# Three-branch gated attention block with Strassen-style gate and output products

A Trainium2 kernel in Tile, and a series of changes to it. Each change is traced through the code, then its result is given.

The kernel projects the normalised input through `w_in` with operands split into high and low F32R parts, runs attention branches A, B and C, weights them with sigmoid gates and forms the output with a residual. In the late phase each `strassen` call computes seven block products in two passes of eight `Product` units: `FIRST` has four products, `SECOND` has three. Their sums live in pool `pl`, whose tags b0 to b3 have two PSUM banks each, and `ev` combines them into the quadrants c11, c12, c21 and c22 of the `R` tiles. `later` queues deferred work on a clock that `tick` moves by 0.5 after every third matmul. `manual_schedule` covers TensorE, VectorE, ScalarE and GpSimd, so each issues in code order, while dependencies between tiles bring the waits across engines.

## The inputs

The reference program's inputs, by name, type and shape:

~~~text
x: float32 [1, 512, 2048]
mem: float32 [1, 256, 2048]
norm_gain: float32 [1, 2048]
mem_norm_gain: float32 [1, 2048]
w_in: float32 [1, 2048, 12300]
b_forget: float32 [1, 12]
q_gain_a: float32 [1, 64]
k_gain_a: float32 [1, 64]
sinks_a: float32 [1, 12]
q_gain_b: float32 [1, 64]
k_gain_b: float32 [1, 64]
q_gain_c: float32 [1, 128]
k_gain_c: float32 [1, 128]
w_mem_kv: float32 [1, 2048, 1024]
w_branch_a: float32 [1, 768, 2048]
w_branch_b: float32 [1, 768, 2048]
w_branch_c: float32 [1, 512, 2048]
w_out: float32 [1, 2048, 2048]
~~~

## The kernel

This version passes the check below. Parts that the changes do not touch are left out, as marked.

~~~python
import heapq
import itertools
from contextlib import ExitStack
import numpy as np
import concourse.bass as bass
import concourse.tile as tile
from concourse import mybir
from concourse._compat import with_exitstack
from concourse.masks import make_identity
F32 = mybir.dt.float32
F32R = mybir.dt.float32r
AF = mybir.ActivationFunctionType
ALU = mybir.AluOpType
AX = mybir.AxisListType
PSUM = bass.MemoryType.PSUM
P = 128
D = 2048
S = 512
M = 256
KT = D // P
NT = S // P
EPS = 1e-6
NEG = -1e30
QA, KA, VA, ZA = 0, 768, 1024, 1280
QB, KB, VB, ZB, FB = 2048, 2816, 3584, 4352, 5120
QC, ZC, GATE = 5132, 5644, 6156
UK = 2
BOFF = (0, 512, 1024, 896)
BASES_B = ((15, 24, 35.5, 46, 54, 70.5), (15, 24, 34.5, 47, 58, 71.5))
BASES_A = (12, 19, 23.5, 37.5, 43, 48.5, 52, 69.5, 73.5, 78.5, 83, 89)
BASES_C = (10, 18, 26, 34)
STEPS_B = (-11, -8, -4, -2, 0, 1, 1.5, 2.5, 3, 5, 12, 12.5, 14, 15.5)
STEPS_A = (-6, -5, 0, -1.5, 6.5, 8, 11)
STEPS_C = (-7, -5, 0.5, 1, 6.5, 8, 11)
@with_exitstack
def tile_hybrid_block(ctx, tc, xT, x, memT, mem, ng, mng, w_in, b_forget, gqa, gka, sinks, gqb, gkb, gqc, gkc,
# ... lines 37 to 39 left out
    cp = ctx.enter_context(tc.tile_pool(name="cp", bufs=1))
    yp = ctx.enter_context(tc.tile_pool(name="yp", bufs=1))
    wp = ctx.enter_context(tc.tile_pool(name="wp", bufs=2))
    psp = tc.tile_pool(name="ps", bufs=1, space=PSUM)
    ps = psp.__enter__()
    def f32(ap):
        return ap.bitcast(F32)
    cp.tile([P, 96], F32, name="lead")
    ident = cp.tile([P, P], F32, name="ident")
    make_identity(nc, ident)
    ah = [cp.tile([P, UK, S], F32R, name=f"ah{i}", tag=f"ah{i}") for i in range(KT // UK)]
    al = [cp.tile([P, UK, S], F32R, name=f"al{i}", tag=f"al{i}") for i in range(KT // UK)]
    def place(n, name, dtype=F32):
        return yp.tile([P, 2, S], dtype, tag=f"ys{n}", name=name)
    ys = {}
    def ysv(br, i):
        if (br, i // 2) not in ys:
            ys[br, i // 2] = place({"B": 0, "A": 3, "C": 6}[br] + i // 2, f"ys{br}{i // 2}")
        return ys[br, i // 2][:, i % 2, :]
    rstdb = cp.tile([P, S], F32, name="rstdb")
    relt = cp.tile([P, 256], F32, name="relt")
    ngt = cp.tile([P, KT], F32, name="ngt")
    mngt = cp.tile([P, KT], F32, name="mngt")
    ac.dma_start(out=ngt, in_=ng)
    gains = {}
    mhalf = cp.tile([P, 8], F32, name="mhalf")
    po.memset(mhalf, -0.5)
    ac.activation(relt[:, :8], mhalf, AF.Exp)
    def late_constants():
# ... lines 69 to 73 left out
        for name, g, d in (("qa", gqa, 64), ("ka", gka, 64), ("qb", gqb, 64), ("kb", gkb, 64), ("qc", gqc, 128), ("kc", gkc, 128)):
            t = cp.tile([P, 1], F32, name=f"g_{name}")
            for o in range(0, P, d):
                sy.dma_start(out=t[o:o + d, :], in_=g)
            if name[0] == "q":
                t2 = cp.tile([P, 1], F32, name=f"gs_{name}")
# ... lines 80 to 83 left out
    nsink = cp.tile([P, 12], F32, name="nsink")
    bfor = cp.tile([P, 12], F32, name="bfor")
    rstds = cp.tile([P, 16], F32, name="rstds")
    rstd, rstd2, mrstd = rstds[:, 0:NT], rstds[:, NT:2 * NT], rstds[:, 2 * NT:2 * NT + 2]
    cq = cp.tile([P, NT, 12], F32, name="cq")
    cdram = nc.dram_tensor("c_rows", (12, S), F32, kind="Internal").ap()
    ysd = {n: nc.dram_tensor(f"ys_{n}", (k * P, S), F32, kind="Internal").ap() for n, k in (("A", 6), ("B", 6), ("C", 4))}
    gdr = [nc.dram_tensor(f"gates_{i}", (S, D), F32, kind="Internal").ap() for i in range(3)]
    ytd = nc.dram_tensor("y_T", (D, S), F32, kind="Internal").ap()
# ... lines 93 to 95 left out
    def at_slot(t, f):
        heapq.heappush(agenda, (t, next(seq), f))
    def later(dt, f):
        at_slot(clock[0] + dt, f)
    def tick():
        clock[0] += 0.5
        while agenda and agenda[0][0] <= clock[0]:
            heapq.heappop(agenda)[2]()
        for c in list(chains):
            c.advance()
    def flush():
        assert not chains
        while agenda:
            heapq.heappop(agenda)[2]()
    chains, chain_end = [], [0.0]
    free = {"T": 2, "P": 2, "PT": 1, "Q": 3, "KH": 3, "KL": 2, "bias": 2, "cb": 2}
    def release(*names):
        for n in names:
            free[n] += 1
    class Chain:
        def __init__(self, base, steps):
            self.base = base
            self.steps = list(steps)
            chains.append(self)
# ... lines 120 to 132 left out
    def w_tile(which, dtype=F32R):
        return wp.tile([P, 2, 512], dtype, tag=f"w{which}", name=f"w{which}{cnt[0]}")
# ... lines 135 to 146 left out
    def w_split(raw, n):
        h, l = w_tile("b"), w_tile("c")
        res = []
        for i in range(2):
            hi, lo = h[:, i, :], l[:, i, :]
            ac.copy(hi[:, :n], raw[:, i, :n])
            def low(i=i, hi=hi, lo=lo):
                ve.tensor_sub(lo[:, :n], raw[:, i, :n], f32(hi[:, :n]))
# ... lines 155 to 160 left out
    def psum_pj(name):
        return ps.tile([P, 512], F32, tag="pj", bufs=4, name=name)
    class Stream:
        def __init__(self):
            self.units = []
            self.fetched = 0
            self.next_load = 0
            self.raw, self.loaded = {}, {}
        def add(self, name, segs, kind, act, nkt, evac, pre=None):
            banks = {}
            nu = nkt if kind == "mem" else nkt // UK
            for u in range(nu):
                self.units.append((name, segs, kind, act, evac, pre, u, nu, banks))
        def fetch(self, i):
            while self.fetched <= min(i, len(self.units) - 1):
                name, segs, kind, act, evac, pre, u, nu, banks = self.units[self.fetched]
                self.raw[self.fetched] = weights(u * P if kind == "mem" else u * UK * P, segs, kind != "mem")
                self.fetched += 1
        def load(self, i):
            while self.next_load <= min(i, len(self.units) - 1):
                j = self.next_load
                name, segs, kind, act, evac, pre, u, nu, banks = self.units[j]
                if pre is not None and kind != "mem":
                    pre(u)
                if j == 0:
# ... lines 186 to 193 left out
        def run(self, i):
            self.load(i + 1)
            if i >= 8:
                self.fetch(i + 2)
            name, segs, kind, act, evac, pre, u, nu, banks = self.units[i]
            ws = self.loaded.pop(i)
            xh, xl = act(u)
# ... lines 201 to 208 left out
            for b, w, k, t in work:
                todo[b] = todo.get(b, 0) + 3
                if u == 0 and b not in banks:
                    banks[b] = psum_pj(f"{name}_{b}")
            fresh = set(banks) if u == 0 else set()
            seqs = []
            for b, w, k, t in work:
                hi, lo, n = ws[w]
                c = slice(t * P, (t + 1) * P)
                if kind == "chan":
                    pb = banks[b]
                    ops = [(hi[:, c], xh[:, k, :]), (hi[:, c], xl[:, k, :]), (lo[:, c], xh[:, k, :])]
                else:
                    pb = banks[b][:, :n]
                    ops = [(xh[:, k, c], hi[:, :n]), (xh[:, k, c], lo[:, :n]), (xl[:, k, c], hi[:, :n])]
                seqs.append([(b, pb, a, m) for a, m in ops])
# ... lines 225 to 227 left out
            for ops in seqs:
                for b, pb, a, m in ops:
                    todo[b] -= 1
                    pe.matmul(pb, a, m, start=b in fresh, stop=last and not todo[b])
                    fresh.discard(b)
                    done += 1
                    if last and not todo[b]:
                        evac(b, banks[b])
                    if done % 3 == 0:
                        tick()
    st = Stream()
    def act_x(u):
        return ah[u], al[u]
    tok = tc.tile_pool(name="tok", bufs=1)
    tokp = tok.__enter__()
    early = tc.tile_pool(name="early", bufs=1)
    earlyp = early.__enter__()
    acc = earlyp.tile([P, UK, S], F32, name="acc")
    def x_part(u, t, k):
        g = ngt[:, u * UK + k:u * UK + k + 1]
        ac.activation(ah[u][:, k, :], t[:, k, :], AF.Copy, scale=g)
        return lambda: ve.scalar_tensor_tensor(out=al[u][:, k, :], in0=t[:, k, :], scalar=g, in1=f32(ah[u][:, k, :]),
                                               op0=ALU.mult, op1=ALU.subtract)
    def first_unit(segs):
        (w, c0, n), = segs
        raw, h, l = w_tile("a", F32), w_tile("b"), w_tile("c")
        t = earlyp.tile([P, UK, S], F32, tag="xraw", bufs=3, name="xraw0")
# ... lines 255 to 267 left out
    def load_x(u):
        if u == 0:
            return
        t = earlyp.tile([P, UK, S], F32, tag="xraw", bufs=3, name=f"xraw{u}")
# ... lines 272 to 274 left out
        sq = earlyp.tile([P, UK, S], F32, tag="xsq", bufs=2, name=f"xsq{u}")
        def square():
            ac.activation(sq, t, AF.Square)
            po.tensor_tensor(acc, acc, sq, op=ALU.add)
        later(1.5, square)
    def x_norm():
        ones = earlyp.tile([P, 2], F32, name="ones")
# ... lines 282 to 286 left out
        v = earlyp.tile([P, NT], F32, name="v_x")
# ... lines 288 to 290 left out
    def x_rows():
        bb = earlyp.tile([P, NT, P], F32, name="rstd_cols")
        ve.tensor_copy(bb, rstd.unsqueeze(2).to_broadcast([P, NT, P]))
        rb = sbank("rstd_rows")
        for t in range(NT):
            pe.matmul(rb[:, t * P:(t + 1) * P], bb[:, t, :], ident, start=(t == 0), stop=(t == NT - 1))
        ve.tensor_copy(rstdb, rb)
    def power(out_ap, v, n):
        po.tensor_tensor(out_ap, v, mhalf[:, :n], op=ALU.pow)
    def mem_norm(t0):
        ss = earlyp.tile([P, 2, 2], F32, name="ss_m")
        def load(t, c):
            r = earlyp.tile([P, 1024], F32, tag="xtok", bufs=2, name=f"xt{t}{c}")
            sy.dma_start(out=r, in_=mem[t * P:(t + 1) * P, c * 1024:(c + 1) * 1024])
            later(10, lambda: ac.activation(r, r, AF.Square, accum_out=ss[:, t, c:c + 1]))
        def finish():
            v = earlyp.tile([P, 2], F32, name="v_m")
            ve.tensor_tensor(v, ss[:, :, 0], ss[:, :, 1], op=ALU.add)
            ve.tensor_scalar(v, v, 1.0 / D, EPS, op0=ALU.mult, op1=ALU.add)
            power(mrstd, v, 2)
# ... lines 311 to 313 left out
    def qk_tile(name, tag, n, bufs):
        return tokp.tile([P, NT, n], F32, tag=tag, bufs=bufs, name=name)
    def normalise(t, nh, hd, name, wait, bare=None):
        n = nh * hd
        r = cp.tile([P, 3, 8], F32, tag="nr", bufs=4, name=f"nr_{name}")
        ss, v, rs = (r[:, i, :nh] for i in range(3))
        tv = t.rearrange("p (h d) -> p h d", d=hd)
        def square():
            j = tokp.tile([P, 512], F32, tag="sc", bufs=2, name=f"sq_{name}")
            ac.activation(j[:, :n], t, AF.Square)
            later(1, lambda: mean(j))
        def mean(j):
            ve.tensor_reduce(ss, j[:, :n].rearrange("p (h d) -> p h d", d=hd), axis=AX.X, op=ALU.add)
            ve.tensor_scalar(v, ss, 1.0 / hd if bare is None else rstd2[:, bare:bare + 1], EPS, op0=ALU.mult, op1=ALU.add)
            power(rs, v, nh)
        def scale():
            if bare is not None:
                ve.tensor_scalar(rs, rs, rstd[:, bare:bare + 1], None, op0=ALU.mult)
            ve.tensor_tensor(tv, tv, rs.unsqueeze(2).to_broadcast([P, nh, hd]), op=ALU.mult)
# ... lines 333 to 336 left out
    def evac_qk(key, tag, n, hd, bufs, scale=rstd, nt=NT, after=None, wait=0.5):
        nh = n // hd
        state = {}
        def f(b, pb, c0=0):
            if after is not None:
                after(b, pb)
            if b == 0:
                state["t"] = tokp.tile([P, nt, n], F32, tag=tag, bufs=bufs, name=f"t_{key}")
            t = state["t"]
            if scale is None:
                ac.copy(t[:, b, :], pb[:, c0:c0 + n])
            else:
                ac.activation(t[:, b, :], pb[:, c0:c0 + n], AF.Copy, scale=scale[:, b:b + 1])
            normalise(t[:, b, :], nh, hd, f"{key}{b}", wait, b if scale is None else None)
            if b == nt - 1:
                toks[key] = t
        return f
    def evac_v(key, nh):
        state = {}
        def f(b, pb, c0=0):
            if b == 0:
                state["v"] = tokp.tile([P, NT, nh, P], F32R, tag="V", bufs=1, name=f"V_{key}")
# ... lines 359 to 367 left out
    fl = cp.tile([P, NT, 12], F32, name="fl")
    def evac_f(b, pb):
        ve.scalar_tensor_tensor(out=fl[:, b, :], in0=pb[:, 384:396], scalar=rstd[:, b:b + 1], in1=bfor,
                                op0=ALU.mult, op1=ALU.add)
        if b == NT - 1:
            later(5, forget)
    def forget():
        def T(n):
            return earlyp.tile([P, NT * 12], F32, name=f"f_{n}")
# ... lines 377 to 395 left out
    def forget_rows(lfv):
# ... lines 397 to 401 left out
        rows = earlyp.tile([12, S], F32, name="f_rows")
        ve.tensor_copy(rows, tp[:12, :])
        zero = earlyp.tile([12, S], F32, name="f_zero")
        po.memset(zero, 0.0)
        cr = earlyp.tile([12, S], F32, name="f_cum")
# ... lines 407 to 409 left out
    def forget_cols(cr):
        free["T"] -= 1
        later(1, lambda: release("T"))
        tq = tbank("f_tq")
        for t in range(NT):
            pe.transpose(tq[:, t * 12:(t + 1) * 12], cr[:, t * P:(t + 1) * P], ident[:12, :12])
        ve.tensor_copy(cq.rearrange("p t h -> p (t h)"), tq[:, :48])
# ... lines 417 to 419 left out
    def tbank(name):
        return ps.tile([P, 512], F32, tag="T", bufs=2, name=name)
    def sbank(name):
        return ps.tile([P, 512], F32, tag="S", bufs=2, name=name)
    def avbank(name):
        return ps.tile([P, 512], F32, tag="T", bufs=2, name=name)
    def heads_T(t, col, nt, name):
        tb = tbank(name)
        for k in range(nt):
            pe.transpose(tb[:, k * P:(k + 1) * P], t[:, k, col:col + P], ident)
        return tb
    def q_stack(tb, half, g, name, n=S):
        q = at.p.tile([P, S], F32R, tag="Q", bufs=3, name=name)
        r = slice(half * 64, half * 64 + 64)
        ac.activation(q[0:64, :], tb[r, :], AF.Copy, scale=g[r, :])
        later(1, lambda: ve.scalar_tensor_tensor(out=q[64:128, :], in0=tb[r, :], scalar=g[r, :], in1=f32(q[0:64, :]),
                                                 op0=ALU.mult, op1=ALU.subtract))
        return q
    def k_stack(tb, half, g, name):
        kh = at.p.tile([P, S], F32R, tag="KH", bufs=3, name=name)
# ... lines 440 to 447 left out
    def split(dst_hi, dst_lo, src):
        ac.copy(dst_hi, src)
        def low():
            ve.tensor_tensor(dst_lo, src, f32(dst_hi), op=ALU.subtract)
            release("T")
        later(0.5, low)
    def pv_out(av, dst, half, name):
        def copy():
            tmp = tokp.tile([P, 512], F32, tag="sc", bufs=2, name=name)
            ac.copy(tmp[0:64, :], av[64:128, :])
            later(1, lambda: add(tmp))
        def add(tmp):
            ve.tensor_tensor(dst, av[0:64, :], tmp[0:64, :], op=ALU.add)
            release("T")
        later(0.5, copy)
    def scores(dst, q, kh, kl, i, ks):
        qs = slice(i * P, (i + 1) * P)
        pe.matmul(dst, q[:, qs], kh[:, ks], start=True, stop=False)
        pe.matmul(dst, q[:, qs], kl[:, ks], start=False, stop=True)
    def scaled(p, den, i):
        ve.reciprocal(den[:, 4 + i:5 + i], den[:, i:i + 1])
        po.tensor_scalar(p, p, den[:, 4 + i:5 + i], None, op0=ALU.mult)
    def head_B(h, kv):
        s = {}
        def s1(i):
            q, kh, kl, v, hv, cb = kv()
            if i == 0:
                s["p"] = at.p.tile([P, 1280], F32, tag="P", bufs=2, name=f"pB{h}")
                s["den"] = cp.tile([P, 16], F32, tag="den", bufs=2, name=f"denB{h}")
# ... lines 477 to 489 left out
        def sb(i):
            n = (i + 1) * P
            bi = at.p.tile([P, S], F32, tag="bias", bufs=2, name=f"biB{h}_{i}")
            po.tensor_scalar(bi[:, :n], kv()[5][:, :n], -1.0, cq[:, i, h:h + 1], op0=ALU.mult, op1=ALU.add)
            po.affine_select(out=bi[:, i * P:n], in_=bi[:, i * P:n], pattern=[[-1, P]], compare_op=ALU.is_ge,
                             fill=NEG, base=0, channel_multiplier=1)
            s["b", i] = bi
        def s2(g):
            p = s["p"]
            if g == 0:
                s["hi"] = at.p.tile([P, 1280], F32R, tag="PH", bufs=1, name=f"phB{h}")
                s["lo"] = at.p.tile([P, 1280], F32R, tag="PL", bufs=1, name=f"plB{h}")
# ... lines 502 to 510 left out
        def s3():
            q, kh, kl, v, hv, cb = kv()
            av = avbank(f"avB{h}")
            for j in range(NT):
                n = S - j * P
                for w, t in enumerate((s["hi"], s["lo"])):
                    pe.matmul(av[:, j * P:], v[:, j, hv, :], t[:, BOFF[j]:BOFF[j] + n],
                              start=(j == 0 and w == 0), stop=(j == NT - 1 and w == 1))
            pv_out(av, ysv("B", h // 2)[(h % 2) * 64:(h % 2) * 64 + 64, :], h % 2, f"avsB{h}")
        def done():
            release("Q", "KH", "KL", *(["cb"] if h % 2 else []))
# ... lines 522 to 529 left out
    def head_A(h, kv):
        s = {}
        def s1(pr):
            q, kh, kl, v, hv = kv()
            if pr == 0:
                bi = s["bi"] = at.p.tile([P, S], F32, tag="bias", bufs=2, name=f"biA{h}")
                po.tensor_scalar(bi[:, :256], relt, -float(slopes[h]), None, op0=ALU.mult)
                p = at.p.tile([P, 1280], F32, tag="P", bufs=2, name=f"pA{h}")
                s["den"] = cp.tile([P, 16], F32, tag="den", bufs=2, name=f"denA{h}")
# ... lines 539 to 553 left out
        def s2(g):
            pv = s["p"]
            if g == 0:
                s["hi"] = at.p.tile([P, 1280], F32R, tag="PH", bufs=1, name=f"phA{h}")
                s["lo"] = at.p.tile([P, 1280], F32R, tag="PL", bufs=1, name=f"plA{h}")
# ... lines 559 to 568 left out
        def s3():
            q, kh, kl, v, hv = kv()
            av = avbank(f"avA{h}")
            for j in (0, 2, 1, 3):
                n = 256 if j < 3 else 128
                for w, t in enumerate((s["hi"], s["lo"])):
                    pe.matmul(av[:, j * P:j * P + n], v[:, j, hv, :], t[:, j * 256:j * 256 + n],
                              start=(j == 0 and w == 0), stop=(j == 3 and w == 1))
            pv_out(av, ysv("A", h // 2)[(h % 2) * 64:(h % 2) * 64 + 64, :], h % 2, f"avsA{h}")
        def done():
            release("Q", "bias", *(["KH", "KL"] if h % 3 == 2 else []))
# ... lines 580 to 582 left out
    def head_C(h, kv):
        s = {}
        def s1(pr):
            qh, ql, kh, kl, vh, vl = kv()
            if pr == 0:
                p = at.p.tile([P, 1280], F32, tag="P", bufs=2, name=f"pC{h}")
                s["den"] = cp.tile([P, 16], F32, tag="den", bufs=2, name=f"denC{h}")
# ... lines 590 to 604 left out
        def s2(j):
            pv = s["p"]
            if j == 0:
                s["hi"] = at.p.tile([P, 1280], F32R, tag="PH", bufs=1, name=f"phC{h}")
                s["lo"] = at.p.tile([P, 1280], F32R, tag="PL", bufs=1, name=f"plC{h}")
# ... lines 610 to 613 left out
        def s3():
# ... lines 615 to 623 left out
            y = ysv("C", h)
            later(1, lambda: ac.copy(y, av))
            later(1, lambda: release("T"))
        def done():
            release("Q", "Q", "KH", "KH")
# ... lines 629 to 631 left out
    def plan(bases, heads):
        t0 = clock[0]
        for base, steps in zip(bases, heads, strict=True):
            Chain(t0 + base, steps)
    def heads_B(part):
        cache = {}
        def prep(pr, which):
            if which == "q":
                cb = at.p.tile([P, 2, S], F32, tag="cb", bufs=2, name=f"cb{part}{pr}")
# ... lines 641 to 649 left out
        def mk(hl):
            def kv():
                q, k = cache[hl // 2, "q"][hl % 2], cache[hl // 2, "k"][hl % 2]
                return q, k[0], k[1], toks[f"vB{part}"], hl, cache[hl // 2, "c"][:, hl % 2, :]
            pre = [(STEPS_B[0], ["T", "Q", "Q", "cb"], lambda: prep(hl // 2, "q")),
                   (STEPS_B[1], ["T", "KH", "KH", "KL", "KL"], lambda: prep(hl // 2, "k"))] if hl % 2 == 0 else []
            return pre + head_B(part * 6 + hl, kv)
# ... lines 657 to 659 left out
        def prep_q(h):
            part, pr = h // 6, (h % 6) // 2
            tq = heads_T(toks[f"qA{part}"], pr * P, NT, f"tqA{h}")
            qc_[h // 2] = [q_stack(tq, e, gains["qa"], f"qA{h}{e}") for e in range(2)]
            later(1, lambda: release("T"))
        def prep_k(g):
            tk = heads_T(toks["kA"], (g // 2) * P, NT, f"tkA{g}")
            kc_[g] = k_stack(tk, g % 2, gains["ka"], f"kA{g}")
            later(1, lambda: release("T"))
        def mk(h):
            def kv():
                g = h // 3
                return qc_[h // 2][h % 2], kc_[g][0], kc_[g][1], toks["vA"], g
            pre = [(STEPS_A[0], ["T", "Q", "Q"], lambda: prep_q(h))] if h % 2 == 0 else []
            pre += [(STEPS_A[1], ["T", "KH", "KL"], lambda: prep_k(h // 3))] if h % 3 == 0 else []
            return pre + head_A(h, kv)
        return [mk(h) for h in range(12)]
    def heads_C():
        cache = {}
        def prep_q(h):
            tq = heads_T(toks[f"qC{h // 2}"], (h % 2) * P, NT, f"tqC{h}")
            qh = at.p.tile([P, S], F32R, tag="Q", bufs=3, name=f"qhC{h}")
            ql = at.p.tile([P, S], F32R, tag="Q", bufs=3, name=f"qlC{h}")
# ... lines 683 to 687 left out
        def prep_k(h):
            tk = heads_T(toks["mk"], h * P, 2, f"tkC{h}")
            kh = at.p.tile([P, S], F32R, tag="KH", bufs=3, name=f"khC{h}")
            kl = at.p.tile([P, S], F32R, tag="KH", bufs=3, name=f"klC{h}")
# ... lines 692 to 696 left out
        def mk(h):
            def kv():
                return cache["q", h] + cache["k", h] + toks["mv"]
            return [(STEPS_C[0], ["T", "Q", "Q"], lambda: prep_q(h)), (STEPS_C[1], ["T", "KH", "KH"], lambda: prep_k(h))] + head_C(h, kv)
        return [mk(h) for h in range(4)]
    def two(f, g, split_at):
        def e(b, pb):
            f(b, pb, 0)
            g(b, pb, split_at)
        return e
# ... lines 707 to 718 left out
    for part in range(2):
        st.add(f"qA{part}", [(w_in, QA + part * 384, 384)], "tok", act_x, KT, evac_qk(f"qA{part}", "tq", 384, 64, 2))
    st.add("kvA", [(w_in, KA, 512)], "tok", act_x, KT, two(evac_qk("kA", "tk", 256, 64, 1), evac_v("vA", 4), 256))
    n_p3 = len(st.units)
    mact = {}
    def load_m(k0):
        if k0 == 0:
            mem_acts(0)
        if k0 % 2 == 1 and k0 + 1 < KT:
            mem_acts((k0 + 1) // 2)
    def mem_acts(u):
        t = tokp.tile([P, 512], F32, tag="sc", bufs=2, name=f"mraw{u}")
# ... lines 731 to 735 left out
        def part(k):
            g = mngt[:, u * UK + k:u * UK + k + 1]
            ac.activation(h[:, k, :], tv[:, k, :], AF.Copy, scale=g)
            later(0.5, lambda: ve.scalar_tensor_tensor(out=l[:, k, :], in0=tv[:, k, :], scalar=g, in1=f32(h[:, k, :]),
                                                       op0=ALU.mult, op1=ALU.subtract))
# ... lines 741 to 747 left out
    def evac_m(b, pb):
# ... lines 749 to 752 left out
        if t == 0:
            mvs["v"] = tokp.tile([P, 2, 2, 512], F32R, tag="VC", bufs=1, name="V_C")
# ... lines 755 to 763 left out
    def evac_z(c):
        state, mul = {}, []
        def f(b, pb):
            br, i = zorder[2 * c + b // 2]
            e = b % 2
            ysv(br, i)
            y = ys[br, i // 2]
            if e == 0:
                state[b] = (at.p.tile([P, 2, S], F32, tag="cb", bufs=2, name=f"z{br}{i}") if c < 2
                            else place(b // 2, f"z{br}{i}"))
            z = state[b - e]
            ve.tensor_tensor(z[:, e, :], pb, rstdb, op=ALU.mult)
# ... lines 776 to 778 left out
            def last():
                ve.tensor_tensor(y, y, z, op=ALU.mult)
                sy.dma_start(out=ysd[br][i * P:(i + 2) * P, :].rearrange("(k p) n -> p k n", p=P), in_=y)
            mul.append((z, last))
            if b == 3:
# ... lines 784 to 787 left out
    def add_z(c):
        segs = [(w_in, zcol[br] + i * P, 2 * P) for br, i in zorder[2 * c:2 * c + 2]]
        st.add(f"z{c}", segs, "chan", act_x, KT, evac_z(c))
    add_z(0)
    st.add("mem", [(w_mem, 0, 512)], "mem", lambda u: tuple(a[:, u % UK:u % UK + 1, :] for a in mact[u // UK]), KT,
           evac_m, load_m)
    st.add("qC", [(w_in, QC, 512)], "tok", act_x, KT, two(ev_c[0], ev_c[1], 256))
    n_p4 = len(st.units)
    for c in range(1, 4):
# ... lines 797 to 799 left out
    NP = KT // 2
    ax, ay = {}, {}
    FIRST = (("P1", 0, 0), ("P5", 1, 1), ("P6", 2, 3), ("P4", 3, 2))
    SECOND = (("P2", 1, 0), ("P7", 0, 2), ("P3", 2, 1))
    def tiles_of(t):
        return slice(t * P, (t + 1) * P), slice(2 * P + t * P, 2 * P + (t + 1) * P)
    ring = {"xs": 0, "R": 0}
    def xs_tile(name):
        ring["xs"] += 1
        return place(3 + ring["xs"] % 2, f"{name}_{ring['xs']}")
    def r_tile(name):
        ring["R"] += 1
        return place((0, 1, 2, 6)[ring["R"] % 4], f"{name}_{ring['R']}")
    def fetch_x(xs, u, dram):
        sy.dma_start(out=xs, in_=dram[u * 2 * P:(u + 1) * 2 * P, :].rearrange("(k p) n -> p k n", p=P))
    def source(u, dram, name):
        xs = xs_tile(name)
        fetch_x(xs, u, dram)
        return xs
    def blocks(xs):
        return xs.rearrange("p k (t n) -> p (k t) n", t=2)
    def parts(hi, lo, src, dt=0.5):
        ac.copy(hi, src)
        later(dt, lambda: ve.tensor_tensor(lo, src, f32(hi), op=ALU.subtract))
    def x_tiles(u, name):
        ax[u] = tuple(cp.tile([P, 4, 256], F32R, tag=f"a{p}{u}", name=f"x{p}{name}{u}") for p in "hl")
        return ax[u]
    def y_tiles(u, name):
        ay[u] = tuple(gp[0].tile([P, 3, 256], F32R, tag=f"b{p}{u}", name=f"y{p}{name}{u}") for p in "hl")
        return ay[u]
    def add(out, a, b):
        ve.tensor_tensor(out, a, b, op=ALU.add)
    def sub(out, a, b):
        ve.tensor_tensor(out, a, b, op=ALU.subtract)
    def combine_x(u, xs, name):
        a, b, c, d = (blocks(xs)[:, i, :] for i in range(4))
        add(b, b, d)
        sub(c, b, a)
        parts(*x_tiles(u, name), blocks(xs), 1)
    def combine_y(u, xs, name):
        a, b, c, d = (blocks(xs)[:, i, :] for i in range(4))
        add(d, b, d)
        sub(d, d, a)
        sub(d, c, d)
        sub(b, a, b)
        parts(*y_tiles(u, name), blocks(xs)[:, 1:4, :], 1)
    def combine_both(u, xs, s, name, dx):
# ... lines 847 to 850 left out
        sub(b, a, b)
        def first():
            h, l = x_tiles(u, name)
            parts(h[:, 0:4:3, :], l[:, 0:4:3, :], bl[:, 0:4:3, :])
            parts(h[:, 1:3, :], l[:, 1:3, :], s, 1)
            later(1, second)
        def second():
            sub(d, c, s[:, 1, :])
            parts(*y_tiles(u, name), bl[:, 1:4, :])
        later(dx, first)
    class Late:
        def __init__(self):
            self.units = []
            self.done = {"load": 0, "sums": 0, "early": 0, "split": 0}
        def step(self, what, i):
            while self.done[what] <= min(i, len(self.units) - 1):
                getattr(self.units[self.done[what]], what)()
                self.done[what] += 1
        def run(self, lo, hi):
            for i in range(lo, hi):
                self.step("load", i + 3)
                self.step("split", i + 1)
                later(0.5, lambda: self.step("sums", i + 2))
                later(2, lambda: self.step("early", i + 2))
                self.units[i].run()
    late = Late()
    wcnt = [0]
    def raw_tile():
        wcnt[0] += 1
        return gp[0].tile([P, 4, 512], F32, tag="raw", bufs=3, name=f"rawl{wcnt[0]}")
    def halves():
        n = wcnt[0]
        return ((w_tile("a"), w_tile("c")), (w_tile("b"), gp[0].tile([P, 2, 512], F32R, tag="wd", bufs=2, name=f"wd{n}")))
    def mm(count, *args, **kw):
        pe.matmul(*args, **kw)
        count[0] += 1
        if count[0] % 3 == 0:
            tick()
    class Product:
        def __init__(self, dram, c, u, second, banks, done, pre=None):
            self.dram, self.c, self.u, self.second, self.banks, self.done, self.pre = dram, c, u, second, banks, done, pre
        def load(self):
            w, c, k = self.dram, self.c, 2 * self.u * P
            if self.pre is not None:
                self.pre(self.u)
            self.raw = raw = raw_tile()
            if self.second:
                sy.dma_start(out=raw[:, 0:2, :], in_=w[k + P:k + 2 * P, c:c + 1024].rearrange("p (a n) -> p a n", a=2))
                sy.dma_start(out=raw[:, 2, :], in_=w[k:k + P, c + 512:c + 1024])
# ... lines 900 to 902 left out
        def sums(self):
            b = [self.raw[:, i, :] for i in range(4)]
            if self.second:
                sub(b[2], b[1], b[2])
            else:
                sub(b[1], b[1], b[0])
                sub(b[3], b[3], b[1])
                sub(b[2], b[3], b[2])
            self.w, self.halves = {}, []
        def half(self, n):
            hi, lo = halves()[n]
            some = sorted(wa for m, xa, wa in (SECOND if self.second else FIRST)[2 * n:2 * n + 2])
            k = len(some)
            src = self.raw[:, some[0]:some[-1] + 1:max(some[-1] - some[0], 1), :]
            ac.copy(hi[:, :k, :], src)
            for i, wa in enumerate(some):
                self.w[wa] = (hi[:, i, :], lo[:, i, :])
            return lambda: ve.tensor_tensor(lo[:, :k, :], src, f32(hi[:, :k, :]), op=ALU.subtract)
        def early(self):
            self.low = self.half(0)
        def split(self):
            self.low()
            later(1.5, self.half(1))
        def run(self):
            u = self.u
            xh, xl = ay[u] if self.second else ax[u]
            count = [0]
            for n, (m, xa, wa) in enumerate(SECOND if self.second else FIRST):
                hi, lo = self.w[wa]
                for t in range(2):
                    if u == 0:
                        tag = TAGS[(n + self.banks["turn"]) % 4]
                        self.banks[m, t] = gp[1].tile([P, 512], F32, tag=tag, name=f"{m}_{wcnt[0]}_{t}")
                    o = self.banks[m, t]
                    c = slice(t * P, (t + 1) * P)
                    for i, (x, w) in enumerate(((xh, hi), (xl, hi), (xh, lo))):
                        mm(count, o, x[:, xa, c], w, start=(u == 0 and i == 0), stop=(u == NP - 1 and i == 2))
                    if u == NP - 1:
                        self.done(m, t, o)
    TAGS = ("b0", "b1", "b2", "b3")
    turns = [2]
    def strassen(w, c, finish, resid=None):
        R, X = {}, {}
        def ev(m, t, o):
            if m == "P1":
                for h in range(2):
                    R[h, t] = r_tile("R")
                ac.copy(R[0, t][:, 0, :], o)
                return
            (c11, c12), (c21, c22) = (tuple(R[h, t][:, i, :] for i in range(2)) for h in range(2))
            if m == "P5":
                R["P5", t] = o
            elif m == "P6":
                add(c21, o, c11)
                add(c12, R["P5", t], c21)
            elif m == "P4":
                sub(c21, c21, o)
                if resid is not None:
                    later(4 + 3 * t, lambda: add(c22, c12, X[1, t][:, 1, :]))
                    later(5 + 3 * t, lambda: (add(R[0, t], R[0, t], X[0, t]), add(c21, c21, X[1, t][:, 0, :])))
            elif m == "P2":
                add(c11, o, c11)
            elif m == "P7":
                add(c22, o, c12 if resid is None else c22)
                add(c21, o, c21)
                finish(1, t, R[1, t])
            else:
                add(c12, o, c12)
                finish(0, t, R[0, t])
        def load_resid():
            for n in range(4):
                h, t = n % 2, n // 2
                X[h, t] = place((5, 7, 3, 4)[n], f"res{c}_{n}")
                sy.dma_start(out=X[h, t], in_=resid[tiles_of(t)[h], c:c + 1024].rearrange("p (a n) -> p a n", a=2))
        banks = {"turn": turns[0]}
        turns[0] += 3
        for g in (False, True):
            for u in range(NP):
                pre = None
                if resid is not None and g and u == 0:
                    def pre(u):
                        load_resid()
                late.units.append(Product(w, c, u, g, banks, ev, pre))
    def plan_x(left):
        def one(u, xs, s, free_at):
            fetch_x(xs, u, xT)
            def norm():
                for k in range(2):
                    ve.scalar_tensor_tensor(out=xs[:, k, :], in0=xs[:, k, :], scalar=ngt[:, 2 * u + k:2 * u + k + 1],
                                            in1=rstdb, op0=ALU.mult, op1=ALU.mult)
            later(3.5, norm)
            later(4, lambda: combine_both(u, xs, s, "x", max(0.5, free_at - clock[0])))
        def low(u, at):
            t = raw_tile()
            one(u, t[:, 0:2, :], t[:, 2, :].rearrange("p (k n) -> p k n", k=2), at)
        def high(u, at):
            n = 2 if u % 2 else 4
            one(u, place(n, f"xs{u}"), place(n + 1, f"ss{u}")[:, 0, :].rearrange("p (k n) -> p k n", k=2), at)
        t0 = left - 32
        freed = [clock[0] + t0 + 4.5 + 4 * u for u in range(NP)]
        starts = [t0 - 13, t0 - 9, t0 - 5, t0 - 1, t0 + 8, t0 + 20, t0 + 24.5, t0 + 28.5]
        for u in range(NP):
            later(max(0, starts[u]), lambda u=u: (low if u < 3 else high)(u, freed[u]))
        for dt, what, i in ((17, "load", 0), (20, "load", 1), (23, "load", 2), (26, "sums", 0), (28, "early", 0), (29, "sums", 1)):
# ... lines 1007 to 1009 left out
    def gates(gi, cpair):
        c = cpair * 1024
        def finish(h, t, r):
            def fin():
                ac.activation(r, r, AF.Sigmoid)
                ac.dma_start(out=gdr[gi][tiles_of(t)[h], c:c + 1024].rearrange("p (a n) -> p a n", a=2), in_=r)
            later(1, fin)
        strassen(w_in, GATE + gi * D + c, finish)
# ... lines 1018 to 1021 left out
    BR = (("B", w_b, 3, 1, 0), ("A", w_a, 3, 0, 3), ("C", w_c, 2, 2, 6))
    y_split = {}
    y_acc = {}
    def plan_ys():
        def one(br, p, q):
            xs = source(p, ysd[br], f"y{br}")
            def two():
                h = cp.tile([P, UK, S], F32R, tag=f"ah{q}", name=f"ysh{q}")
                l = cp.tile([P, UK, S], F32R, tag=f"al{q}", name=f"ysl{q}")
                parts(h, l, xs, 1)
                y_split[q] = (h, l)
            later(3, two)
        n = 0
        for br, w, npair, gi, base in BR:
            for p in range(npair):
                later(2.5 * n, lambda br=br, p=p, q=base + p: one(br, p, q))
                n += 1
    ucnt = [0]
    class Branch:
        def __init__(self, cg, bi, p, banks, g):
            self.cg, self.bi, self.p, self.banks, self.g = cg, bi, p, banks, g
        def load(self):
            br, w, npair, gi, base = BR[self.bi]
            self.raw = raw_tile()
            sy.dma_start(out=self.raw[:, 0:2, :],
                         in_=w[self.p * 2 * P:(self.p + 1) * 2 * P, self.cg * 512:(self.cg + 1) * 512]
                         .rearrange("(k p) n -> p k n", p=P))
        def sums(self):
            pass
        def early(self):
            pass
        def split(self):
            br, w, npair, gi, base = BR[self.bi]
            self.hi, self.lo = halves()[0]
            parts(self.hi, self.lo, self.raw[:, 0:2, :], 1)
            if self.p == 0:
                for i in range(2):
                    t = r_tile(f"g{br}")
                    sy.dma_start(out=t, in_=gdr[gi][i * 2 * P:(i + 1) * 2 * P, self.cg * 512:(self.cg + 1) * 512]
                                 .rearrange("(b p) n -> p b n", p=P))
                    self.g[2 * i], self.g[2 * i + 1] = t[:, 0, :], t[:, 1, :]
        def run(self):
            br, w, npair, gi, base = BR[self.bi]
            xh, xl = y_split[base + self.p]
            first, last = self.p == 0, self.p == npair - 1
            if first:
                self.banks["tags"] = tags = TAGS[2 * (ucnt[0] % 2):][:2]
                for b in range(4):
                    self.banks[b] = gp[1].tile([P, 512], F32, tag=tags[b // 2], name=f"u{br}{self.cg}_{b}")
                ucnt[0] += 1
            count = [0]
            for b in range(4):
                c = slice(b * P, (b + 1) * P)
                for k in range(2):
                    for i, (x, wt) in enumerate(((xh, self.hi), (xl, self.hi), (xh, self.lo))):
                        mm(count, self.banks[b], x[:, k, c], wt[:, k, :], start=(first and k == 0 and i == 0),
                           stop=(last and k == 1 and i == 2))
                if last:
                    self.evac(b)
            if self.cg == 3 and last and self.bi < 2:
                plan_y(range(3 * self.bi, 3 * self.bi + 3))
        def evac(self, b):
            o, g = self.banks[b], self.g[b]
            if self.bi == 0:
                if b % 2 == 0:
                    y_acc["t"] = place(5 + b, f"y{self.cg}{b}")
                y_acc[b] = y_acc["t"][:, b % 2, :]
                ve.tensor_tensor(y_acc[b], o, g, op=ALU.mult)
# ... lines 1090 to 1092 left out
            (ve if self.bi == 2 else po).tensor_tensor(y, y, g, op=ALU.add)
            if self.bi == 2 and b == 3:
                flip(self.cg, dict(y_acc), self.banks["tags"])
    def plan_y(us):
        def one(u):
            xs = source(u, ytd, "t")
            later(2.5, lambda: combine_x(u, xs, "y"))
        for n, u in enumerate(us):
            later(2.5 * n, lambda u=u: one(u))
    def flip(cg, y, tags):
        def pair(q):
            u = 2 * cg + q
            banks = []
            for j in range(2):
                bank = gp[1].tile([P, 512], F32, tag=tags[q], name=f"yt{u}_{j}")
                for b in range(4):
                    pe.transpose(bank[:, b * P:(b + 1) * P], y[b][:, (2 * q + j) * P:(2 * q + j + 1) * P], ident)
                banks.append(bank)
            def out():
                xs = xs_tile(f"yT{u}")
                for j in range(2):
                    ac.copy(xs[:, j, :], banks[j])
                sy.dma_start(out=ytd[u * 2 * P:(u + 1) * 2 * P, :].rearrange("(k p) n -> p k n", p=P), in_=xs)
                later(1.5, lambda: combine_y(u, xs, "y"))
            later(0.5, out)
        later(1.5, lambda: pair(0))
        later(4 if cg < 3 else 1.5, lambda: pair(1))
        if cg == 3:
            later(9, lambda: plan_y((6, 7)))
    for cg in range(4):
        for bi, (br, w, npair, gi, base) in enumerate(BR):
            banks, g = {}, {}
            for p in range(npair):
                late.units.append(Branch(cg, bi, p, banks, g))
    n_branch = len(late.units)
    def outputs(cpair):
        c = cpair * 1024
        cols = slice(c, c + 1024)
        def finish(h, t, r):
            (ac if h else sy).dma_start(out=out[tiles_of(t)[h], cols].rearrange("p (a n) -> p a n", a=2), in_=r)
        strassen(w_out, c, finish, resid=x)
    for cpair in range(2):
        outputs(cpair)
    def run(lo, hi):
        for k in range(lo, hi):
            st.run(k)
    manual = tc.manual_schedule(engines={mybir.EngineType.PE, mybir.EngineType.DVE, mybir.EngineType.Activation, mybir.EngineType.Pool})
    manual.__enter__()
    wz = earlyp.tile([P, S], F32R, name="wz")
# ... lines 1142 to 1154 left out
    atp = tc.tile_pool(name="at", bufs=1)
    at.p = atp.__enter__()
    for e in range(2):
        kt = at.p.tile([P, S], F32R, name=f"kl{e}", tag=f"kl{e}")
# ... lines 1159 to 1167 left out
    k = n_p4
    while k < n_p5 - 8 and (chains or k < n_p4 + 10 or clock[0] < chain_end[0] + 1.5):
        run(k, k + 1)
        k += 1
# ... lines 1172 to 1174 left out
    with tc.tile_pool(name="gp", bufs=1) as pool:
# ... lines 1176 to 1179 left out
        with tc.tile_pool(name="pl", bufs=2, space=PSUM) as pool:
# ... lines 1181 to 1186 left out
_NAMES = ["xT", "x", "memT", "mem", "ng", "mng", "w_in", "b_forget", "gqa", "gka", "sinks", "gqb", "gkb", "gqc", "gkc",
          "w_mem", "w_a", "w_b", "w_c", "w_out", "relm"]
def kernel(**inputs):
    import concourse.bacc as bacc
    from concourse.bass_utils import run_bass_kernel_spmd
    def layer(n):
        return np.asarray(inputs[n])[0]
# ... lines 1194 to 1208 left out
    for n in _NAMES:
        a = np.ascontiguousarray(vals[n])
        arrays[f"in_{n}_dram"] = a
        args[n] = nc.dram_tensor(f"in_{n}_dram", a.shape, mybir.dt.from_np(a.dtype), kind="ExternalInput").ap()
    out = nc.dram_tensor("out_0_dram", (S, D), F32, kind="ExternalOutput").ap()
# ... lines 1214 to 1218 left out
~~~

## The check

Each version is built for the chip and then run in the instruction-level simulator with its race detector on. The run must end, and the outputs must be finite and agree with the reference within bounds. A version can fail by a data race (a PSUM bank conflict among them), a semaphore race, a deadlock, NaN or inf, wrong values, a read of memory that it has not written, or a refusal by the build. The simulator fills memory that was never written with NaN and refuses most reads of bytes that still belong to an earlier tile. Tile gives a tile its slot at its first write; tiles of one tag take their slots in the order in which the code first writes them, while other ready work may be reordered; a deadlock over slots is found when the kernel is built.

## Change 1, to the kernel above

~~~diff
--- before.py
+++ after.py
@@ -930,13 +930,15 @@
             for n, (m, xa, wa) in enumerate(SECOND if self.second else FIRST):
                 hi, lo = self.w[wa]
                 for t in range(2):
-                    if u == 0:
+                    if u == 0 and m != "P2":
                         tag = TAGS[(n + self.banks["turn"]) % 4]
                         self.banks[m, t] = gp[1].tile([P, 512], F32, tag=tag, name=f"{m}_{wcnt[0]}_{t}")
+                        if m == "P1":
+                            self.banks["P2", t] = self.banks[m, t]
                     o = self.banks[m, t]
                     c = slice(t * P, (t + 1) * P)
                     for i, (x, w) in enumerate(((xh, hi), (xl, hi), (xh, lo))):
-                        mm(count, o, x[:, xa, c], w, start=(u == 0 and i == 0), stop=(u == NP - 1 and i == 2))
+                        mm(count, o, x[:, xa, c], w, start=(u == 0 and i == 0 and m != "P2"), stop=(u == NP - 1 and i == 2))
                     if u == NP - 1:
                         self.done(m, t, o)
     TAGS = ("b0", "b1", "b2", "b3")
@@ -959,9 +961,12 @@
                 sub(c21, c21, o)
                 if resid is not None:
                     later(4 + 3 * t, lambda: add(c22, c12, X[1, t][:, 1, :]))
-                    later(5 + 3 * t, lambda: (add(R[0, t], R[0, t], X[0, t]), add(c21, c21, X[1, t][:, 0, :])))
+                    later(5 + 3 * t, lambda: (add(c12, c12, X[0, t][:, 1, :]), add(c21, c21, X[1, t][:, 0, :])))
             elif m == "P2":
-                add(c11, o, c11)
+                if resid is None:
+                    ac.copy(c11, o)
+                else:
+                    add(c11, o, X[0, t][:, 0, :])
             elif m == "P7":
                 add(c22, o, c12 if resid is None else c22)
                 add(c21, o, c21)
@@ -976,6 +981,7 @@
                 sy.dma_start(out=X[h, t], in_=resid[tiles_of(t)[h], c:c + 1024].rearrange("p (a n) -> p a n", a=2))
         banks = {"turn": turns[0]}
         turns[0] += 3
+        first, second = banks, banks
         for g in (False, True):
             for u in range(NP):
                 pre = None
@@ -1116,7 +1122,7 @@
                 later(1.5, lambda: combine_y(u, xs, "y"))
             later(0.5, out)
         later(1.5, lambda: pair(0))
-        later(4 if cg < 3 else 1.5, lambda: pair(1))
+        later(4, lambda: pair(1))
         if cg == 3:
             later(9, lambda: plan_y((6, 7)))
     for cg in range(4):
~~~

The change accumulates P2 into P1's PSUM tiles without a fresh start, rewrites the P2 evacuation and residual adds to suit, and delays `flip`'s last `pair(1)` to 4 slots. Two things are to be checked: whether P1's tiles still hold their sums and written-bits when P2 begins, and whether `pair(1)`'s transposes get banks under `tags[1]` without waiting on PE work queued behind them.

`self.banks["P2", t]` is the tile that P1 opened with `start` at `u == 0`, and it stays live until P2's evacuation. No other matmul enters its bank, and `ac.copy(R[0, t][:, 0, :], o)` only reads it. The Trainium skill's PSUM page says that a matmul without the flag adds where the written-bit is set. On the chip, P2 therefore adds onto P1, and `o` is the sum that the new evacuation needs.

For `cg == 3`, `flip` is called after its unit's last tick, at clock C, with `tags` b2 and b3. The next unit is the first `Product` of `outputs(0)`: 24 matmuls, one tick of 0.5 per three. Its four products first write eight tiles, two per tag, the last at matmul 22. Six gate calls (three gates, two halves of `D` each) come before it, so its `turn` is 20 and P4's tag is b3. C + 4 arrives at matmul 24, when P4 holds both slots of b3.

`pair(1)`'s transpose waits for such a slot. P4 frees it only by `sub(c21, c21, o)`, after its matmuls at `u == NP - 1`, and those stand behind the transpose on PE. The build deadlocks.

Verdict: it deadlocks.

Result: the version deadlocked.

~~~text
DeadlockException: Deadlock detected!
Tile res0_0_12812 (needed by I-12813, InstDMACopy from kernel.py::981) is waiting for a slot of tag 'ys5' of pool 'yp' (bufs=1); all of that tag's slots are held by y30_12254.
Tile res0_1_12814 (needed by I-12815, InstDMACopy from kernel.py::981) is waiting for a slot of tag 'ys7' of pool 'yp' (bufs=1); all of that tag's slots are held by y32_12269.
Tile yt7_0_12605 (needed by I-12606, InstMatmult from kernel.py::1115) is waiting for a slot of tag 'b3' of pool 'pl' (bufs=2); all of that tag's slots are held by P4_135_0_12590, P4_135_1_12601.
Tile res0_3_12818 (needed by I-12819, InstDMACopy from kernel.py::981) is waiting for a slot of tag 'ys4' of pool 'yp' (bufs=1); all of that tag's slots are held by t_23_12688.
[cut]
~~~

## Change 2, to the kernel above

~~~diff
--- before.py
+++ after.py
@@ -936,7 +936,7 @@
                     o = self.banks[m, t]
                     c = slice(t * P, (t + 1) * P)
                     for i, (x, w) in enumerate(((xh, hi), (xl, hi), (xh, lo))):
-                        mm(count, o, x[:, xa, c], w, start=(u == 0 and i == 0), stop=(u == NP - 1 and i == 2))
+                        mm(count, o, x[:, xa, c], w, start=(u == 0 and i == 0 and m != "P2"), stop=(u == NP - 1 and i == 2))
                     if u == NP - 1:
                         self.done(m, t, o)
     TAGS = ("b0", "b1", "b2", "b3")
@@ -959,9 +959,12 @@
                 sub(c21, c21, o)
                 if resid is not None:
                     later(4 + 3 * t, lambda: add(c22, c12, X[1, t][:, 1, :]))
-                    later(5 + 3 * t, lambda: (add(R[0, t], R[0, t], X[0, t]), add(c21, c21, X[1, t][:, 0, :])))
+                    later(5 + 3 * t, lambda: (add(c12, c12, X[0, t][:, 1, :]), add(c21, c21, X[1, t][:, 0, :])))
             elif m == "P2":
-                add(c11, o, c11)
+                if resid is None:
+                    ac.copy(c11, o)
+                else:
+                    add(c11, o, X[0, t][:, 0, :])
             elif m == "P7":
                 add(c22, o, c12 if resid is None else c22)
                 add(c21, o, c21)
@@ -976,6 +979,7 @@
                 sy.dma_start(out=X[h, t], in_=resid[tiles_of(t)[h], c:c + 1024].rearrange("p (a n) -> p a n", a=2))
         banks = {"turn": turns[0]}
         turns[0] += 3
+        first, second = banks, banks
         for g in (False, True):
             for u in range(NP):
                 pre = None
@@ -1116,7 +1120,7 @@
                 later(1.5, lambda: combine_y(u, xs, "y"))
             later(0.5, out)
         later(1.5, lambda: pair(0))
-        later(4 if cg < 3 else 1.5, lambda: pair(1))
+        later(4, lambda: pair(1))
         if cg == 3:
             later(9, lambda: plan_y((6, 7)))
     for cg in range(4):
~~~

The change drops P2's `start` while P2 keeps its own `gp[1].tile`, evacuates P2 without adding the old `c11`, and delays `flip`'s last `pair(1)` to 4 slots. Two things are to be checked: whether P2's first matmul may accumulate on what its newly taken bank holds, and whether `pair(1)`'s transposes get banks under `tags[1]` without waiting on PE work queued behind them.

P2 is entry 0 of `SECOND` and P1 is entry 0 of `FIRST`, so both use `TAGS[(0 + turn) % 4]`, and P2's new tiles take the two slots that P1's tiles filled. Those banks hold P1's sums with written-bits set. A first matmul without `start` adds onto bytes of an earlier tile, which the simulator refuses. That is a fault, but it needs the kernel to run.

The last `flip` belongs to the twelfth branch group, so `tags[1]` is b3. It queues `pair(1)` at clock C + 4, where C is the clock at the end of the last `Branch.run`. In the unit that follows, P1, P5, P6 and P4 issue six matmuls each and reach C + 4 only at matmul 24. P4's tiles were first written at matmuls 19 and 22, so both slots of b3 are gone when `pair(1)` asks.

P4 releases them only after its last matmuls, in the seventh unit after this one. PE issues in code order, and its next instruction is the transpose that lacks a slot. This deadlock is found at build, before any refused read.

Verdict: it deadlocks.

Result: the version deadlocked.

~~~text
DeadlockException: Deadlock detected!
Tile res0_0_12824 (needed by I-12825, InstDMACopy from kernel.py::979) is waiting for a slot of tag 'ys5' of pool 'yp' (bufs=1); all of that tag's slots are held by y30_12266.
Tile res0_1_12826 (needed by I-12827, InstDMACopy from kernel.py::979) is waiting for a slot of tag 'ys7' of pool 'yp' (bufs=1); all of that tag's slots are held by y32_12281.
Tile yt7_0_12617 (needed by I-12618, InstMatmult from kernel.py::1113) is waiting for a slot of tag 'b3' of pool 'pl' (bufs=2); all of that tag's slots are held by P4_135_0_12602, P4_135_1_12613.
Tile res0_3_12830 (needed by I-12831, InstDMACopy from kernel.py::979) is waiting for a slot of tag 'ys4' of pool 'yp' (bufs=1); all of that tag's slots are held by t_23_12700.
[cut]
~~~

## Change 3, to the kernel above

~~~diff
--- before.py
+++ after.py
@@ -930,9 +930,11 @@
             for n, (m, xa, wa) in enumerate(SECOND if self.second else FIRST):
                 hi, lo = self.w[wa]
                 for t in range(2):
-                    if u == 0:
+                    if u == 0 and m != "P2":
                         tag = TAGS[(n + self.banks["turn"]) % 4]
                         self.banks[m, t] = gp[1].tile([P, 512], F32, tag=tag, name=f"{m}_{wcnt[0]}_{t}")
+                        if m == "P1":
+                            self.banks["P2", t] = self.banks[m, t]
                     o = self.banks[m, t]
                     c = slice(t * P, (t + 1) * P)
                     for i, (x, w) in enumerate(((xh, hi), (xl, hi), (xh, lo))):
~~~

The change allocates no tiles for P2 and points `self.banks["P2", t]` at P1's tiles, with P2's `start` flag and evacuation unchanged. Two things are to be checked: whether P1's copy into `c11` is ordered before P2's first matmul overwrites that bank, and whether holding P1's tiles through the second pass leaves slots for every later tile of their tag.

`ac.copy(R[0, t][:, 0, :], o)` is emitted in the first pass at `u == NP - 1`, and P2's first matmul in the second pass at `u == 0`. `banks` is one dictionary for both passes, so both instructions name one tile. A read followed by a write of the same tile is a tracked dependency, and PE waits for ScalarE's copy. `start` then overwrites the bank, `o` becomes P2 alone, and `add(c11, o, c11)` joins P2 to the P1 already in `c11`.

P1's tiles keep both slots of tag `turn % 4` through two passes. In the second pass P7 and P3 use `turn + 1` and `turn + 2`, so neither asks for it. The next `strassen` adds 3: its P1 lands on P4's old tag, and its P5 on the held one, after P2's adds in code order. Those adds need nothing that is emitted after them.

Branch groups also start after the gates' last P2 adds. The last `flip` queues both pairs at 1.5 slots, which is matmul 9 of the next unit, before P6 starts at matmul 13. No slot request waits on later work.

Verdict: it passes the check.

Result: the version passed the check.

## Change 4, to the kernel above

~~~diff
--- before.py
+++ after.py
@@ -959,9 +959,12 @@
                 sub(c21, c21, o)
                 if resid is not None:
                     later(4 + 3 * t, lambda: add(c22, c12, X[1, t][:, 1, :]))
-                    later(5 + 3 * t, lambda: (add(R[0, t], R[0, t], X[0, t]), add(c21, c21, X[1, t][:, 0, :])))
+                    later(5 + 3 * t, lambda: (add(c12, c12, X[0, t][:, 1, :]), add(c21, c21, X[1, t][:, 0, :])))
             elif m == "P2":
-                add(c11, o, c11)
+                if resid is None:
+                    ac.copy(c11, o)
+                else:
+                    add(c11, o, X[0, t][:, 0, :])
             elif m == "P7":
                 add(c22, o, c12 if resid is None else c22)
                 add(c21, o, c21)
~~~

The change makes P2's evacuation write `c11` from `o` alone, or from `o` plus the residual, and narrows the earlier residual add on `R[0, t]` to `c12`. Two things are to be checked: whether the `o` handed over for P2 contains all that `c11` must hold apart from the residual, and whether `X[0, t]` stays intact until P2's add reads it.

P2's tiles come from their own `gp[1].tile` call at `u == 0` of the second pass, and the first matmul into each carries `start=(u == 0 and i == 0)`, which overwrites whatever the bank held. After eight units `o` is P2 alone. P1 reached `c11` separately, through `ac.copy(R[0, t][:, 0, :], o)` in the first pass, and the removed `add(c11, o, c11)` was the line that joined the two. Now `ac.copy(c11, o)` or `add(c11, o, X[0, t][:, 0, :])` overwrites P1.

`X[0, t]` is loaded by `load_resid` under tags ys5 and ys3. Any later tile of those tags gets the slot only after P2's add has read it, and the narrowed add gives `c12` its own half once. The residual is intact.

P6's `add(c21, o, c11)` ran while `c11` still held P1, so the other quadrants of that product keep it. `finish(0, t, R[0, t])` passes on a first quadrant without P1: rows 0 to 255 and 512 of every 1024 columns, in the gates and in the output. The values are wrong.

Verdict: it gives wrong values.

Result: the version gave wrong values.

~~~text
output 0 (1, 512, 2048): relative error 4.361e-01 (under 2e-2 is asked for); farthest at (0, 14, 204): -31.65547752380371 for -216.24838256835938
~~~
